# A change to a kernel

A Trainium2 kernel in raw Bass. Each change is traced through the code before it is run; then its result is given, and at the end why.

## The inputs

From the reference program:

~~~python
D_MODEL = 1024
BATCH = 1
SEQ = 512
DEPTH = 1
CHUNK = 64
N_META = 16
Q_BLOCK = 128
EPS = 1e-6
ROPE_THETA = 10000.0
CONV_W = 256
CONV_K = 3
MLA_HEADS = 8
QK_NOPE = 64
QK_ROPE = 32
QK_HEAD = QK_NOPE + QK_ROPE
V_HEAD = 64
MLA_W = MLA_HEADS * V_HEAD
Q_RANK = 256
KV_RANK = 128
RET_HEADS = 4
RET_HEAD = 64
RET_W = RET_HEADS * RET_HEAD
D_MIX = CONV_W + MLA_W + RET_W
IN_SPLITS = (CONV_W, CONV_W, CONV_W, CONV_W, Q_RANK, KV_RANK, QK_ROPE, MLA_W, RET_W, RET_W, RET_W, RET_W)
D_IN = int(np.sum(IN_SPLITS))
IN_OFFSETS = tuple(int(o) for o in np.cumsum(IN_SPLITS)[:-1])
MEM_LEN = 256
GLA_HEADS = 4
GLA_DK = D_MODEL // 8
GLA_DV = D_MODEL // 4
GLA_GATE_RANK = 16
GLA_GATE_TEMP = 16.0
GLA_CHUNK = 64
DSA_HEADS = 8
DSA_KV_HEADS = 2
DSA_HEAD_DIM = 128
IDX_HEADS = 8
IDX_DIM = 64
IDX_TOPK_MAX = 256
MEM_HEADS = 4
MEM_HEAD_DIM = D_MODEL // 4
N_GROUPS = 4
EXPERTS_PER_GROUP = 4
N_EXPERTS = N_GROUPS * EXPERTS_PER_GROUP
EXPERT_TOPK = 2
D_EXPERT = D_MODEL // 4
def setup_inputs(seed=0):
    out = dict(first_inputs(seed))
    for name, value in second_inputs(seed + 1).items():
        if name != "x":
            out[name + "_2"] = value
    return out
def setup_inputs(seed=0):
    import zlib
    import numpy as np
    out = dict(_drawn_inputs(seed))
    spreads = {}
    factors = {'conv_b': 3.946,
     'q_a_norm': 5.877,
     'kv_a_norm': 3.555,
     'q_norm': 8.0,
     'k_norm': 4.273,
     'g_mem_2': 6.32,
     'gla_norm_2': 31.957,
     'dsa_q_norm_2': 28.918,
     'dsa_k_norm_2': 26.239,
     'idx_k_norm_2': 14.692,
     'mem_q_norm_2': 8.0,
     'mem_k_norm_2': 7.805,
     'b_r1_2': 61.921,
     'b_r2_2': 56.877,
     'b_gla_a2_2': 3.387,
     'g_ffn_2': 8.0}
    for name, (base, spread) in spreads.items():
        noise = np.random.default_rng([zlib.crc32(name.encode()), seed]).standard_normal(out[name].shape)
        drawn = base * np.exp(spread * noise) if base else spread * noise
        out[name] = jnp.asarray(drawn.astype(out[name].dtype))
    for name, factor in factors.items():
        out[name] = (out[name] * factor).astype(out[name].dtype)
    return out
~~~

## The kernel

This version passes the check below. Parts that the changes do not touch are left out, as marked.

~~~python
from contextlib import ExitStack
import numpy as np
import concourse.bass as bass
from concourse import mybir
F32 = mybir.dt.float32
F32R = mybir.dt.float32r
ALU = mybir.AluOpType
ACTF = mybir.ActivationFunctionType
X = mybir.AxisListType.X
P = 128
D = 1024
KC = D // P
SEQ = 512
NT = SEQ // P
# ... lines 15 to 22 left out
MEM = 256
# ... lines 24 to 28 left out
N_EXP = 16
D_EXP = 256
# ... lines 31 to 47 left out
class Progress:
    def __init__(self, nc, ctx, engine, sections, known):
        self.sems = {s: ctx.enter_context(nc.semaphore(f"{engine}_done_{s}")) for s in sections}
        self.count = dict.fromkeys(sections, 0)
# ... lines 52 to 55 left out
    def done(self, *keys):
        self.count[self.section] += 1
        for key in keys:
            assert key not in self.at, key
            self.at[key] = (self.section, self.count[self.section])
        return self.sems[self.section], 1
    def after(self, *key):
        section, value = self.known.get(key, (self.section, 1)) if not self.ends else self.known[key]
        return self.sems[section], value
# ... lines 65 to 68 left out
    def add(name, src, cols, chunks=KC, per=2):
# ... lines 70 to 119 left out
LAST_E = (N_EXP - 2, N_EXP - 1)
# ... lines 121 to 154 left out
    order = [("mla_transposes", 0), ("mla_transposes", 1)]
# ... lines 156 to 181 left out
    for i, step in enumerate(these):
# ... lines 183 to 187 left out
def make_order():
    order = [("constants",), ("norm", "h")]
# ... lines 190 to 213 left out
    for step in [x for s in spread(steps, [[p] for p in item("gate01", "w_o01", "gate10")]) for x in s]:
# ... lines 215 to 225 left out
        steps += [[("mem_values", j - 3)] * (j >= 3) + [("mem_turn", j - 2)] * (2 <= j < n + 2) + [("mem_scores", j)] * (j < n)
                  + [("mem_turn_q", j + 2)] * (2 <= j < 6)]
    g2 = item("gate20")
    order += [x for s in spread(steps, [[p] for p in g2 if p[3] < 3]) for x in s] + [p for p in g2 if p[3] == 3]
    order += [("route_start",)] + item("w_o20", "gate21", "w_o21")
    order += [("mix", "merged")] + item("w_out20")
    last = [[("part", "w_out21", u, b) for u in range(KC // 2)] for b in range(NT)]
    order += last[0]
    order += [last[1][0], ("r_turn", 0), last[1][1], ("r_stat", 0), ("r_logits", 0)] + last[1][2:]
# ... lines 235 to 246 stand in the diff
NORMS = {"h": "ln_w", "h2": "g_mix_2", "mem": "g_mem_2"}
def program(nc, w, out, known):
    order = make_order()
    items = weight_items(w)
    units, first_unit = [], {}
    for step in order:
        if step[0] == "small" or (step[0] == "part" and step[2] == step[3] == 0):
            first_unit[step[1]] = len(units)
            units += items[step[1]]
    x_rows = nc.dram_tensor("x_rows", (N_EXP * E_ROWS, D), F32, kind="Internal").ap()
    mem_keys = nc.dram_tensor("mem_keys", (P, 8 * MEM), F32, kind="Internal").ap()
    mem_vals = nc.dram_tensor("mem_vals", (P, 2 * D), F32, kind="Internal").ap()
    y_rows = nc.dram_tensor("y_rows", (N_EXP * E_ROWS, D), F32, kind="Internal").ap()
    with ExitStack() as ctx:
# ... lines 261 to 264 left out
        def semaphore(name):
            return ctx.enter_context(nc.semaphore(name))
        ps = ctx.enter_context(nc.psum_tensor("ps", [P, 8, 512], F32))
# ... lines 268 to 275 left out
        x1 = sb("x1", [P, NT, D], 113)
# ... lines 277 to 281 left out
        ones = sb("ones", [P, 2], 131.5)
# ... lines 283 to 389 left out
        xs_over = sb("xs_over", [P, NT, D], 48)
        zeros_over = sb("zeros_over", [P, D], 64)
        xrT = sb("xrT", [P, 2, KC, P], SC + 57.5)
        RS = SC + 65.5
# ... lines 394 to 399 left out
        g8 = sb("g8", [P, KC], RS + 3)
# ... lines 401 to 409 left out
        count = sb("count", [P, 1], RS + 5.34375)
        share = sb("share", [P, 2, 4], RS + 5.375)
        rs_sq = sb("rs_sq", [P, 4, 4], RS + 5.40625)
        xe = sb("xe", [P, X_BUFS, D], 81)
        xeT = sb("xeT", [P, 2, KC, P], 93)
        ye = sb("ye", [P, 2, D], 101)
        hid = sb("hid", [P, 2, D_EXP], 109)
        e_silu = sb("e_silu", [P, 2, D_EXP], 111)
        hidT = sb("hidT", [P, 2, D_EXP], RS + 5.5)
        yg = sb("yg", [P, 2 * NT, D], SC + 33.5)
# ... lines 420 to 429 left out
        gu = [sb(f"gu{i}", [P, 2, KC, D_EXP], at) for i, at in enumerate((SC + 33.5, 48, SC + 17.5, 0, 24, SC))]
        dn = [sb(f"dn{i}", [P, 2, D], at) for i, at in enumerate((SC + 49.5, 64, 72, 16, 40, SC + 57.5))]
        bias_in = [semaphore(f"bias_in{i}") for i in range(2)]
        gla_in = semaphore("gla_in")
        mem_landed = semaphore("mem_landed")
        mem_spilled, mem_back = semaphore("mem_spilled"), semaphore("mem_back")
        route_in = semaphore("route_in")
        gu_in = [semaphore(f"gu_in{i}") for i in range(E_SETS)]
        dn_in = [semaphore(f"dn_in{i}") for i in range(E_SETS)]
        xe_in = [semaphore(f"xe_in{i}") for i in range(X_BUFS)]
        ye_out = [semaphore(f"ye_out{i}") for i in range(2)]
        scattered = semaphore("scattered")
        filled, straight = semaphore("filled"), semaphore("straight")
# ... lines 443 to 450 stand in the diff
            total[g % RAW_SLOTS] += 16 * len(pieces)
            landed.append(total[g % RAW_SLOTS])
        const_in = semaphore("const_in")
        mask_in = semaphore("mask_in")
        gains_in = [semaphore(f"gains_in{i}") for i in range(2)]
        zeroed = semaphore("zeroed")
        x_in = semaphore("x_in")
        rope_in = semaphore("rope_in")
        decay_in = semaphore("decay_in")
        stored = semaphore("stored")
        LAST = "combined"
        sections = sections_of(order)
        PE = Progress(nc, ctx, "tensor", sections, known)
        ACT = Progress(nc, ctx, "scalar", sections, known)
        DVE = Progress(nc, ctx, "vector", sections, known)
# ... lines 466 to 468 left out
        NORM_TILES = {"h": [(x1[:, t, :], xs[:, t, :], P) for t in range(NT)] + [(meta[:, :], metas[:, :], N_META)],
                      "h2": [(x1[:, t, :], xs[:, t, :], P) for t in range(NT)],
# ... lines 471 to 500 left out
                        eng.dma_start(g_rows[row:row + 1, 64 * half:64 * half + 64], w[name]).then_inc(gains_in[part], 16)
                elif name == "conv_w":
                    eng.dma_start(g_rows[row:row + 6, :], src.rearrange("j (c p) -> (j c) p", p=P)).then_inc(gains_in[part], 16)
                else:
                    n = src.shape[0] // P
                    eng.dma_start(g_rows[row:row + n, :], src.rearrange("(c p) -> c p", p=P)).then_inc(gains_in[part], 16)
        def overflow_flag(eng, name):
            register = eng.alloc_register(f"{name}_over")
# ... lines 509 to 514 stand in the diff
        def split_slot(g):
            return w_hi[:, g % SPLIT_SLOTS, :], w_lo[:, g % SPLIT_SLOTS, :]
        def split_upto(name, u, b):
            if name == "gate20":
                ends = {0: min(u + 3, KC // 2), NT - 1: u + 4}
            else:
                ends = {0: u + 3}
            return min(len(units), first_unit[name] + ends[b]) if b in ends else None
        def slot_free(g):
# ... lines 524 to 559 left out
        def item_readers(name, b):
# ... lines 561 to 593 left out
            if name.startswith("w_o"):
                return [(DVE, ("gated", int(name[3]), n, b))]
# ... lines 596 to 608 left out
        def _(sp):
            for t in range(NT):
                sp.dma_start(x1[:, t, :], w["x"][0, P * t:P * (t + 1), :]).then_inc(x_in, 16)
# ... lines 612 to 639 left out
            for g, (chunks, n, pieces) in enumerate(units):
# ... lines 641 to 645 left out
                if g in fill_at:
                    if g == fill_at[0]:
                        sp.wait_ge(zeroed, 3)
                    n_fill = N_EXP + len(LAST_E)
                    for e in range(n_fill * (g - fill_at[0]) // len(fill_at), n_fill * (g - fill_at[0] + 1) // len(fill_at)):
                        rows = x_rows[P * e:P * e + P, :] if e < N_EXP else expert_rows(y_rows, LAST_E[e - N_EXP])
# ... lines 652 to 675 left out
            for e in range(N_EXP + 1):
                if e + E_SETS < N_EXP:
                    sp.wait_ge(*PE.after("up", e))
                    load_up(sp, e + E_SETS, e % E_SETS, gu_in[e % E_SETS])
                if e + X_BUFS < N_EXP:
# ... lines 681 to 684 left out
                if e - 1 + E_SETS < N_EXP:
                    sp.wait_ge(*PE.after("down", e - 1))
                    load_down(sp, e - 1 + E_SETS, (e - 1) % E_SETS, dn_in[(e - 1) % E_SETS])
                if e - 1 in LAST_E:
                    continue
                sp.wait_ge(*ACT.after("ye", e - 1))
                sp.wait_ge(*DVE.after("ye", e - 1))
                sp.dma_start(expert_rows(y_rows, e - 1), ye[:, (e - 1) % 2, :]).then_inc(ye_out[(e - 1) % 2], 16)
            for t in range(NT):
                sp.wait_ge(*DVE.after("x", LAST, t))
                sp.dma_start(out[0, P * t:P * (t + 1), :], yg[:, 2 * t, :]).then_inc(stored, 16)
            sp.wait_ge(stored, 16 * NT)
        @block.gpsimd
        def _(pool):
            pool.memset(g_rows[:, :], 0.0).then_inc(zeroed, 1)
            pool.memset(ones[:, :], 1.0).then_inc(zeroed, 1)
# ... lines 701 to 721 left out
                pool.tensor_tensor(x3, x3, qk_gain[0:rows, 1, :].unsqueeze(1).to_broadcast([rows, MLA_H, QKH]),
                                   ALU.mult).then_inc(*POOL.done(("hn2", "k", t)))
            def scatter(ts):
                if ts[0] == 0:
                    pool.wait_ge(filled, 16 * (N_EXP + len(LAST_E)))
                for t in ts:
                    pool.wait_ge(*ACT.after("xs_ffn", t))
                    pool.wait_ge(*DVE.after("pos", t))
                    for i in range(2):
# ... lines 731 to 739 stand in the diff
                        pool.dma_start(expert_rows(x_rows, e, b), zeros_over[:, :]).then_inc(over_filled, 16)
                    pool.wait_ge(over_filled, 16 * len(OVER))
                    for t in range(NT):
                        for i in range(2):
                            pool.indirect_dma_start(x_rows, bass.IndirectOffsetOnAxis(ap=pos[:, t, i:i + 1], axis=0),
                                                    xs_over[:, t, :], None).then_inc(over_filled, 16)
                    pool.wait_ge(over_filled, 16 * (len(OVER) + 2 * NT))
                    for i in range(2):
                        pool.wait_ge(ye_out[i], 16 * (LAST_E[0] // 2))
                    for i, (e, b) in enumerate(OVER):
                        if i:
                            pool.wait_ge(over_y, 16 * i)
                        pool.dma_start(xe[:, 0, :], expert_rows(x_rows, e, b)).then_inc(over_x, 16)
# ... lines 753 to 767 stand in the diff
                for i in range(2):
                    pool.wait_ge(ye_out[i], 16 * (LAST_E[0] // 2))
                pool.wait_ge(*PE.after("down", LAST_E[0] - 2))
                for t in range(NT):
                    for i in range(2):
                        pool.indirect_dma_start(yg[:, 2 * t + i, :], None, y_rows[0:N_EXP * P, :],
                                                bass.IndirectOffsetOnAxis(ap=pos_main[:, t, i:i + 1], axis=0)).then_inc(gathered[t], 16)
            for step, *a in order:
# ... lines 776 to 778 left out
                    barrier(pool, a[0])
                    POOL.section = a[0]
                elif step == "route_start":
                    pool.wait_ge(*PE.after("m_O", NT * MEM_H - 1))
                    pool.memset(all_ones[:, :], float(N_EXP)).then_inc(*POOL.done(("all_ones",)))
                elif step == "small":
                    split_low(min(len(units), first_unit[a[0]] + 3))
                elif step == "part" and split_upto(*a):
# ... lines 787 to 792 stand in the diff
                    gather()
        n_gain_dmas = len(GAINS) // 2 + 1
        @block.tensor
        def _(pe):
            readers = {b: [] for b in range(8)}
            def claim(bank, *who):
                for engine, key in readers[bank]:
                    pe.wait_ge(*engine.after(*key))
# ... lines 801 to 1157 left out
            def r_turn(t):
# ... lines 1159 to 1161 left out
                for k in range(KC):
                    tr = pe.transpose(ps[:, 4 + k // 4, P * (k % 4):P * (k % 4) + P], x1[:, t, P * k:P * k + P], ident[:, :])
# ... lines 1164 to 1192 left out
            def x_turn(e):
                for half in range(2):
                    claim(half, (DVE, ("xeT", e, half)))
# ... lines 1196 to 1200 left out
            def up_product(bank, s, i):
                for k in range(KC):
                    mm = pe.matmul(ps[:, bank, :], xeT[:, i, k, :], gu[s][:, :, k, :], start=(k == 0), stop=(k == KC - 1))
# ... lines 1204 to 1210 left out
            def turned(i):
                for c in range(2):
                    tr = pe.transpose(ps[:, 4, P * c:P * c + P], hid[:, i, P * c:P * c + P], ident[:, :])
                return tr
            def up(e):
                pe.wait_ge(gu_in[e % E_SETS], 32 * (e // E_SETS + 1))
                claim(2 + e % 2, (ACT, ("e_silu", e)), (DVE, ("hid", e)))
                for half in range(2):
                    pe.wait_ge(*DVE.after("xeT", e, half))
                up_product(2 + e % 2, e % E_SETS, e % 2).then_inc(*PE.done(("up", e)))
            def turn(e):
                claim(4, (ACT, ("hidT", e)))
                pe.wait_ge(*DVE.after("hid", e))
                turned(e % 2).then_inc(*PE.done(("turn", e)))
            def down(e):
                pe.wait_ge(dn_in[e % E_SETS], 16 * (e // E_SETS + 1))
                claim(5, *([(DVE, ("yl", e))] if e in LAST_E else [(ACT, ("ye", e))]))
                claim(6, *([(DVE, ("yl", e))] if e in LAST_E else [(DVE, ("ye", e))]))
                pe.wait_ge(*ACT.after("hidT", e))
                down_product(e % E_SETS, e % 2).then_inc(*PE.done(("down", e)))
            def last_hot(i):
# ... lines 1232 to 1241 left out
            def last_rows():
                for i in range(2):
                    pe.wait_ge(*ACT.after("ohT", i))
                    for t in range(NT):
                        for n in range(2):
                            bank = ROW_BANKS[2 * t + n]
                            if i == 0:
                                claim(bank)
                                pe.wait_ge(*DVE.after("yl", LAST_E[0]))
                            else:
                                pe.wait_ge(*DVE.after("yl", LAST_E[1]))
                            cols = slice(512 * n, 512 * n + 512)
                            pe.matmul(ps[:, bank, :], ohT[i][:, P * t:P * t + P], yl_hi[:, i, cols], start=(i == 0), stop=False)
                            mm = pe.matmul(ps[:, bank, :], ohT[i][:, P * t:P * t + P], yl_lo[:, i, cols], start=False, stop=(i == 1))
# ... lines 1256 to 1279 stand in the diff
                claim(6, (DVE, ("lat_v",)))
                for t in range(NT):
                    for c in range(2):
                        pe.matmul(ps[:, 6, t:t + 1], cq_sq[:, c, P * t:P * t + P], ones[:, 0:1], start=(c == 0), stop=(c == 1))
                for t in range(NT):
                    pe.matmul(ps[:, 6, NT + t:NT + t + 1], ckv_sq[:, N_META + P * t:N_META + P * (t + 1)], ones[:, 0:1],
                              start=True, stop=True)
                pe.matmul(ps[0:N_META, 6, 8:9], ckv_sq[:, 0:N_META], ones[:, 0:1], start=True,
# ... lines 1288 to 1297 left out
            for step, *a in order:
# ... lines 1299 to 1364 left out
                    r_logits(*a)
                elif step == "rank":
                    rank_rows(*a)
                elif step == "x_turn":
                    x_turn(*a)
                elif step == "up":
                    up(*a)
                elif step == "turn":
# ... lines 1373 to 1378 stand in the diff
                    last_hot(*a)
                elif step == "last_rows":
                    last_rows()
                elif step == "barrier":
                    barrier(pe, a[0])
                    PE.section = a[0]
        @block.scalar
        def _(act):
# ... lines 1387 to 1401 left out
            def rsqrt_start(key, v):
# ... lines 1403 to 1406 left out
                nc.scalar.activation(v[1], v[1], ACTF.Exp, scale=-0.5).then_inc(*ACT.done(("y0", *key)))
# ... lines 1408 to 1426 left out
            def norm(name):
# ... lines 1428 to 1432 left out
                for k in range(KC):
                    act.wait_ge(*PE.after("T", name, k))
                    nc.scalar.activation(hi[:, k, off:off + n], ps[:, 4 + k % 4, 0:n], ACTF.Copy,
                                         scale=col(NORMS[name], k)).then_inc(*ACT.done(("hi", name, k)))
# ... lines 1437 to 1454 left out
            def evict(name, b):
# ... lines 1456 to 1472 left out
                elif name == "latent":
                    act.wait_ge(*PE.after("acc", name, b))
                    if b == "meta":
                        nc.scalar.activation(ckv_hi[:, 0:N_META], ps[:, 4, 0:N_META], ACTF.Copy,
                                             scale=col("kv_a_norm")).then_inc(*ACT.done(("ckv_hi", "meta")))
                        nc.scalar.activation(ckv_sq[:, 0:N_META], ps[:, 4, 0:N_META],
                                             ACTF.Square).then_inc(*ACT.done(("latent_sq", "meta")))
                    elif b == 2:
                        nc.scalar.activation(ckv_sq[:, N_META:], ps[:, 2, :], ACTF.Square).then_inc(*ACT.done(("latent_sq", 2)))
                        nc.scalar.activation(ckv_hi[:, N_META:], ps[:, 2, :], ACTF.Copy,
                                             scale=col("kv_a_norm")).then_inc(*ACT.done(("ckv_hi",)))
                    else:
                        nc.scalar.activation(cq_sq[:, b, :], ps[:, b, :], ACTF.Square).then_inc(*ACT.done(("latent_sq", b)))
                        nc.scalar.activation(cq_hi[:, b, :], ps[:, b, :], ACTF.Copy,
                                             scale=col("q_a_norm", b)).then_inc(*ACT.done(("cq_hi", b)))
                elif name.startswith("w_uq"):
# ... lines 1489 to 1491 left out
                    nc.scalar.activation(q_sb[:, b, 384 * n:384 * n + 384], ps[:, b, 0:384], ACTF.Copy,
                                         scale=ss[:, 2, b:b + 1]).then_inc(*ACT.done(("q_raw", n, b)))
                elif name.startswith("w_ukv"):
# ... lines 1495 to 1497 left out
                    nc.scalar.activation(dst[:, :, 0:QKN], src[:, :, 0:QKN], ACTF.Copy,
                                         scale=ss[0:rows, 2, NT + b:NT + b + 1]).then_inc(*ACT.done(("k_raw", n, b)))
# ... lines 1500 to 1571 left out
            def r_stat(t):
                act.wait_ge(*DVE.after("r_ss0"))
                act.wait_ge(*DVE.after("x", "w_out21", t))
                nc.scalar.activation(xs_ffn[:, t, :], x1[:, t, :], ACTF.Square,
# ... lines 1576 to 1578 left out
                nc.scalar.activation(xs_ffn[:, t, :].rearrange("r (k p) -> r k p", k=KC), x1[:, t, :].rearrange("r (p k) -> r k p", k=KC),
                                     ACTF.Copy, scale=rs_sq[:, 2, t:t + 1]).then_inc(*ACT.done(("xs_ffn", t)))
            def r_weights():
# ... lines 1582 to 1585 left out
            def up(e):
                act.wait_ge(*PE.after("up", e))
                if e >= 2:
                    act.wait_ge(*DVE.after("hid", e - 2))
                tables(SILU)
                nc.scalar.activation(e_silu[:, e % 2, :], ps[:, 2 + e % 2, 0:D_EXP], ACTF.Silu).then_inc(*ACT.done(("e_silu", e)))
            def turn(e):
                act.wait_ge(*PE.after("turn", e))
                if e >= 2:
                    act.wait_ge(*PE.after("down", e - 2))
                nc.scalar.activation(hidT[:, e % 2, :], ps[:, 4, 0:D_EXP], ACTF.Copy).then_inc(*ACT.done(("hidT", e)))
            def last_hot(i):
                act.wait_ge(*PE.after("ohT", i))
                nc.scalar.activation(ohT[i][:, :], ps[:, 7, :], ACTF.Copy).then_inc(*ACT.done(("ohT", i)))
            def down(e):
                act.wait_ge(*PE.after("down", e))
                if e in LAST_E:
                    i = LAST_E.index(e)
                    act.wait_ge(*DVE.after("slot_share", i))
                    for n in range(2):
                        nc.scalar.activation(yl_hi[:, i, 512 * n:512 * n + 512], ps[:, 5 + n, :], ACTF.Copy,
                                             scale=slot_share[:, i:i + 1]).then_inc(*ACT.done(("yl_hi", e, n)))
                    return
# ... lines 1609 to 1627 stand in the diff
                act.wait_ge(*PE.after("low_t"))
                nc.scalar.activation(low_t[:, :], ps[0:16, 6, :], ACTF.Copy).then_inc(*ACT.done(("low_t",)))
            def gla_decays(h):
                s = h % 2
                act.wait_ge(*PE.after("g_z", h))
                if h:
                    act.wait_ge(*DVE.after("g_la", h - 1))
                nc.scalar.activation(gz[:, :], ps[:, 7, :], ACTF.Identity, bias=col("b_gla_a2_2", h)).then_inc(*ACT.done(("g_z", h)))
                act.wait_ge(*ACT.after("g_z", h))
# ... lines 1637 to 1640 left out
                nc.scalar.activation(gex[:, :], gab[:, :], ACTF.Exp, scale=-1.0).then_inc(*ACT.done(("g_ex", h)))
# ... lines 1642 to 1649 left out
                nc.scalar.activation(g_ke[:, s, :], glc[:, :], ACTF.Exp, scale=k).then_inc(*ACT.done(("g_e3", h)))
                nc.scalar.activation(g_qd[:, s, :], gab[:, :], ACTF.Exp, scale=k).then_inc(*ACT.done(("g_e1", h)))
                nc.scalar.activation(g_ki[:, s, :], gab[:, :], ACTF.Exp, scale=-k).then_inc(*ACT.done(("g_e2", h)))
                nc.scalar.activation(g_dec[:, s, :], gab[:, CHUNK - 1::CHUNK], ACTF.Exp, scale=k).then_inc(*ACT.done(("g_dec", h)))
# ... lines 1654 to 1668 left out
            def mix(tag):
                for c in range(KC):
                    act.wait_ge(*PE.after("mixT", tag, c))
                    nc.scalar.activation(mix_hi[:, c, :], ps[:, 4 + c % 4, :], ACTF.Copy,
                                         scale=col("gla_norm_2", c % 2) if tag == "gla" else 1.0
                                         ).then_inc(*ACT.done(("mix_hi", tag, c)))
            def idx_key():
# ... lines 1676 to 1683 left out
                nc.scalar.activation(ikT[:, :], ps[:, 6, :], ACTF.Copy, scale=col("idx_k_norm_2")).then_inc(*ACT.done(("ikT",)))
# ... lines 1685 to 1691 left out
            def head_transposed(tag, c, dst, n, gain):
                act.wait_ge(*PE.after(tag, c))
                nc.scalar.activation(dst, ps[:, 4 + c % 4, 0:n], ACTF.Copy, scale=gain).then_inc(*ACT.done((tag, c)))
# ... lines 1695 to 1707 left out
            def dsa_scores(j):
                n = P * (j % NT + 1)
                act.wait_ge(*DVE.after("d_nmax", j))
                nc.scalar.activation(d_prob[:, j % 3, 0:n], d_prob[:, j % 3, 0:n], ACTF.Exp, bias=sm[:, 1, j:j + 1],
                                     scale=float(P) ** -0.5, accum_out=sm[:, 2, j:j + 1]).then_inc(*ACT.done(("d_exp", j)))
# ... lines 1713 to 1738 left out
            def mem_turn_q(c):
                act.wait_ge(*PE.after("mqT", c))
                nc.scalar.activation(mqT[:, c, :], ps[:, 6, :], ACTF.Copy, scale=col("mem_q_norm_2", c % 2)).then_inc(*ACT.done(("mqT", c)))
            def mem_scores(j):
# ... lines 1743 to 1745 left out
                nc.scalar.activation(m_prob[:, j % 3, :], ps[:, 4 + j % 2, 0:MEM], ACTF.Exp, bias=sm[:, 1, j:j + 1],
                                     scale=float(MEM) ** -0.5, accum_out=sm[:, 2, j:j + 1]).then_inc(*ACT.done(("m_exp", j)))
# ... lines 1748 to 1762 left out
            def route_start():
# ... lines 1764 to 1771 left out
                act.dma_start(g8[:, :], w["g_ffn_2"][0].rearrange("(p k) -> p k", k=KC)).then_inc(route_in, 16)
# ... lines 1773 to 1789 left out
            def mla_scores(j):
# ... lines 1791 to 1793 left out
                nc.scalar.activation(x, x, ACTF.Exp, bias=sm[:, 1, j:j + 1], scale=float(QKH) ** -0.5,
# ... lines 1795 to 1830 left out
            def mix_ret():
                for c in range(4, 6):
                    act.wait_ge(*PE.after("mixT", 2 + c))
                    nc.scalar.activation(mix_hi[:, 2 + c, :], ps[:, 6 + c % 2, :], ACTF.Copy,
                                         scale=col("ret_norm")).then_inc(*ACT.done(("mix_hi", 2 + c)))
            steps = {"mla_sums": mla_sums, "mla_scores": mla_scores, "mla_turn": mla_turn, "ret_start": ret_start,
                     "ret_values": ret_values, "ret_norm": ret_norm, "mix_mla": mix_mla, "mix_ret": mix_ret, "gla_low": gla_low, "gla_decays": gla_decays,
                     "gla_turn": gla_turn, "gla_values": gla_values, "mix": mix, "idx_key": idx_key,
# ... lines 1839 to 1845 stand in the diff
            for step, *a in order:
                if step == "part" and a[0].startswith("gate") and a[1] == a[2] == 0:
                    b, n = int(a[0][4]), int(a[0][5])
                    if b:
                        act.wait_ge(*DVE.after("gate_sum", b - 1, n, NT - 1))
                    else:
                        act.wait_ge(*PE.after("rel", NT - 1, IDX_H - 1))
                    c = D * b + 512 * n
# ... lines 1854 to 1886 left out
        def _(dve):
# ... lines 1888 to 1948 left out
            def evict(name, b):
# ... lines 1950 to 1982 left out
                elif name.startswith("w_out"):
                    dve.wait_ge(*PE.after("acc", name, b))
                    x = x1[:, b, 512 * n:512 * n + 512]
# ... lines 1986 to 2003 left out
                elif name.startswith("w_o"):
# ... lines 2005 to 2008 left out
                    if br == 0:
                        dve.tensor_tensor(m, ps[:, b, :], gate[:, b, :],
                                          ALU.mult).then_inc(*DVE.done(("gated", br, n, b), ("merged", br, n, b)))
                    else:
                        dve.tensor_tensor(gate[:, b, :], ps[:, b, :], gate[:, b, :],
                                          ALU.mult).then_inc(*DVE.done(("gated", br, n, b)))
                        dve.wait_ge(*DVE.after("gated", br, n, b))
# ... lines 2016 to 2172 left out
            def softmax_step(tag, j, count, largest, probs, scale):
                if j < count:
# ... lines 2175 to 2178 left out
                if j < count:
                    dve.wait_ge(*DVE.after(tag + "_max", j))
                    dve.tensor_scalar(sm[:, 1, j:j + 1], sm[:, 0, j:j + 1], scale, None,
# ... lines 2182 to 2283 left out
            def r_weights():
                link = linked("shares")
                dve.wait_ge(*PE.after("counts"))
                link(dve.tensor_reduce(count[:, :], ps[:, 6, 80:96], X, ALU.max))
                dve.tensor_scalar(over[:, :], count[:, :], float(P * N_EXP), None, ALU.is_gt).then_inc(*DVE.done(("over",)))
                link(dve.tensor_tensor(rt[:, 14, 0:4], rt[:, 14, 0:4], rt[:, 13, 0:4], ALU.subtract))
                link(dve.tensor_scalar(pmf[:, :, :], rt[:, 13:15, 0:4], float(P * N_EXP), None, ALU.is_lt))
                link(dve.scalar_tensor_tensor(pmf[:, :, :], rt[:, 13:15, 0:4], -float(LAST_E[1]), pmf[:, :, :], ALU.add, ALU.mult))
                link(dve.tensor_scalar(pmf[:, :, :], pmf[:, :, :], float(LAST_E[1]), None, ALU.add))
                dve.tensor_copy(pos_main[:, :, :].rearrange("p t i -> p i t"), pmf[:, :, :]).then_inc(*DVE.done(("pos_main",)))
                link(dve.scalar_tensor_tensor(pos_over[:, :, :].rearrange("p t i -> p i t"), rt[:, 13:15, 0:4], float(LAST_E[1]),
# ... lines 2295 to 2304 left out
                link(dve.reciprocal(share[:, 0, :], rt[:, 12, 0:4]))
                link(dve.tensor_tensor(share[:, 1, :], share[:, 0, :], rt[:, 9, 0:4], ALU.mult))
            def last_hot(i):
                if i == 0:
                    link = linked("last")
                    picks = tl[:, 8:16].rearrange("p (t e) -> p t e", e=2)
                    link(dve.tensor_tensor(tl[:, 0:4], share[:, 0, :], share[:, 1, :], ALU.subtract))
                    link(dve.tensor_scalar(picks, r_one[:, :, LAST_E[0]:], 0.0, None, ALU.is_gt))
                    link(dve.tensor_tensor(picks, picks, tl[:, 0:4].unsqueeze(2).to_broadcast([P, NT, 2]), ALU.mult))
                    link(dve.tensor_tensor(picks, picks, share[:, 1, :].unsqueeze(2).to_broadcast([P, NT, 2]), ALU.add))
                    link(dve.tensor_tensor(tl[:, 16:24].rearrange("p (t e) -> p t e", e=2), r_at[:, :, LAST_E[0]:],
                                           base16[:, LAST_E[0]:].unsqueeze(1).to_broadcast([P, NT, 2]), ALU.subtract))
# ... lines 2317 to 2323 left out
            def x_turned(i, half):
                return dve.tensor_tensor(xeT[:, i, 4 * half:4 * half + 4, :], ps[:, half, :].rearrange("p (k n) -> p k n", k=4),
                                         g8[:, 4 * half:4 * half + 4].unsqueeze(2).to_broadcast([P, 4, P]), ALU.mult)
            def gated(i, bank):
                return dve.tensor_tensor(hid[:, i, :].rearrange("r (c p) -> r p c", c=2),
                                         ps[:, bank, D_EXP:2 * D_EXP].rearrange("r (p c) -> r p c", c=2),
                                         e_silu[:, i, :].rearrange("r (p c) -> r p c", c=2), ALU.mult)
            def x_turn(e):
                for half in range(2):
                    dve.wait_ge(*PE.after("xT", e, half))
                    if e >= 2:
                        dve.wait_ge(*PE.after("up", e - 2))
                    x_turned(e % 2, half).then_inc(*DVE.done(("xeT", e, half)))
            def up(e):
                dve.wait_ge(*ACT.after("e_silu", e))
                if e >= 2:
                    dve.wait_ge(*PE.after("turn", e - 2))
                gated(e % 2, 2 + e % 2).then_inc(*DVE.done(("hid", e)))
            def down(e):
                dve.wait_ge(*PE.after("down", e))
                if e in LAST_E:
                    i = LAST_E.index(e)
                    for n in range(2):
                        cols = slice(512 * n, 512 * n + 512)
                        dve.wait_ge(*ACT.after("yl_hi", e, n))
                        lo = dve.scalar_tensor_tensor(yl_lo[:, i, cols], ps[:, 5 + n, :], slot_share[:, i:i + 1],
                                                      yl_hi[:, i, cols].bitcast(F32), ALU.mult, ALU.subtract)
                    lo.then_inc(*DVE.done(("yl", e)))
                    return
# ... lines 2353 to 2378 stand in the diff
                dve.scalar_tensor_tensor(y, y, share[:, 0, t:t + 1], x1[:, t, :], ALU.mult, ALU.add).then_inc(*DVE.done(("x", "first", t)))
                dve.wait_ge(*DVE.after("x", "first", t))
                dve.scalar_tensor_tensor(y, yg[:, 2 * t + 1, :], share[:, 1, t:t + 1], y, ALU.mult,
                                         ALU.add).then_inc(*DVE.done(("x", "second", t)))
            def last_rows():
                for t in range(NT):
                    dve.wait_ge(*DVE.after("x", "second", t))
                    for n in range(2):
                        y = yg[:, 2 * t, 512 * n:512 * n + 512]
                        dve.wait_ge(*PE.after("rows", t, n))
                        dve.tensor_tensor(y, ps[:, ROW_BANKS[2 * t + n], :], y,
                                          ALU.add).then_inc(*DVE.done(*([("x", LAST, t)] if n else [("x", "left", t)])))
# ... lines 2391 to 2521 left out
            def mix_ret():
                for c in range(4, 6):
                    dve.wait_ge(*ACT.after("mix_hi", 2 + c))
                    low_part(("mix_lo", 2 + c), mix_lo[:, 2 + c, :], ps[:, 6 + c % 2, :], mix_hi[:, 2 + c, :], col("ret_norm"))
            steps = {"top_round": top_round, "norm": norm, "norm_scale": norm_scale, "conv": conv, "latent_sums": latent_sums, "mla_sums": mla_sums,
                     "mla_norm": mla_norm, "mla_scores": mla_scores, "mla_turn": mla_turn, "mla_values": mla_values,
                     "ret_scores": ret_scores, "mla_prob": mla_prob, "ret_norm": ret_norm, "mix_mla": mix_mla, "mix_ret": mix_ret, "gla_decays": gla_decays,
                     "gla_turn": gla_turn, "gla_update": gla_update, "gla_rstd": gla_rstd, "mix": mix, "idx_key": idx_key,
# ... lines 2530 to 2536 stand in the diff
                    dve.wait_ge(*PE.after("gains"))
                    dve.tensor_copy(gains[:, :], ps[:, 7, 0:64]).then_inc(*DVE.done(("gains",)))
                    dve.wait_ge(*DVE.after("gains"))
                elif step == "part":
                    if a[0] in META_COLS and a[2] == "meta":
                        meta_add(*a[0:2])
                    elif a[1] == n_units(a[0]) - 1:
                        evict(a[0], a[2])
# ... lines 2545 to 2556 left out
                elif step == "barrier":
                    barrier(dve, a[0])
                    DVE.section = a[0]
                    if a[0] == "dsa":
                        dve.wait_ge(filled, 16 * (N_EXP + len(LAST_E)))
# ... lines 2562 to 2564 left out
        for engine, p in (("tensor", PE), ("scalar", ACT), ("vector", DVE), ("gpsimd", POOL)):
            known[engine] = p.at
            known[engine + " ends"] = p.count
def constants():
# ... lines 2569 to 2591 left out
    return {
# ... lines 2593 to 2599 left out
        "c_base": np.arange(N_EXP, dtype=f),
        "c_slots": N_EXP * np.arange(P, dtype=f),
        "c_before": N_EXP * (j < i).astype(f),
# ... lines 2603 to 2621 left out
~~~

## The check

Each version is built for the chip and then run in the instruction-level simulator with its race detector on. The run must end, and the outputs must be finite and agree with the reference within bounds. A version can fail by a data race, a semaphore race, a deadlock, NaN or inf, wrong values, a read of memory that it has not written, or a refusal by the build. The simulator fills memory that was never written with NaN and refuses most reads of bytes that still belong to an earlier tile.

## Change 1, to the kernel above

~~~diff
--- before.py
+++ after.py
@@ -235,12 +235,12 @@
     order += [last[2][0], ("r_turn", 1), last[2][1], ("r_stat", 1), ("r_logits", 1), ("route", 0)] + last[2][2:] + [("rank", 0)]
     order += [last[3][0], ("r_turn", 2), ("pos", 0), last[3][1], ("r_stat", 2), ("r_logits", 2), ("route", 1, 0)] + last[3][2:]
     order += [("r_turn", 3), ("route", 1, 1), ("rank", 1), ("pos", 1), ("r_stat", 3), ("r_logits", 3), ("route", 2), ("rank", 2), ("pos", 2)]
-    order += [("r_weights",), ("last_hot", 0), ("x_turn", 0)]
+    order += [("r_weights",), ("last_hot", 0), ("over_flag",), ("x_turn", 0)]
     for e in range(N_EXP):
         order += [("up", e)] + [("x_turn", e + 1)] * (e + 1 < N_EXP) + [("down", e - 1)] * (e > 0) + [("turn", e)]
         if e == 2:
             order += [("last_hot", 1)]
-    order += [("overflow",), ("gather",), ("add", 0), ("down", N_EXP - 1), ("add", 1), ("add", 2), ("add", 3), ("last_rows",)]
+    order += [("gather",), ("add", 0), ("down", N_EXP - 1), ("add", 1), ("add", 2), ("add", 3), ("last_rows",), ("overflow",)]
     return order
 def sections_of(order):
     return ["start"] + [step[1] for step in order if step[0] == "barrier"]
@@ -443,8 +443,8 @@
         over_start, over_filled = semaphore("over_start"), semaphore("over_filled")
         gathered = [semaphore(f"gathered{t}") for t in range(NT)]
         over_x, over_w, over_y = semaphore("over_x"), semaphore("over_w"), semaphore("over_y")
-        over_pe, over_act, over_dve = semaphore("over_pe"), semaphore("over_act"), semaphore("over_dve")
-        over_g, over_added = semaphore("over_g"), semaphore("over_added")
+        over_pe, over_act, over_hid = semaphore("over_pe"), semaphore("over_act"), semaphore("over_hid")
+        over_g, over_added, over_stored = semaphore("over_g"), semaphore("over_added"), semaphore("over_stored")
         w_landed = [semaphore(f"w_landed{i}") for i in range(RAW_SLOTS)]
         landed, total = [], [0] * RAW_SLOTS
         for g, (_, _, pieces) in enumerate(units):
@@ -509,6 +509,7 @@
             eng.wait_ge(*DVE.after("over"))
             eng.load([register], over[0:1, 0:1])
             return register
+        over_flags = {}
         OVER = [(e, b) for e in range(N_EXP) for b in range(1, E_ROWS // P)]
         def expert_rows(rows, e, b=0):
             return rows.rearrange("(r e) d -> e r d", e=N_EXP)[e, P * b:P * b + P, :]
@@ -731,9 +732,8 @@
                         pool.indirect_dma_start(x_rows, bass.IndirectOffsetOnAxis(ap=pos[:, t, i:i + 1], axis=0),
                                                 xs_ffn[:, t, :], None).then_inc(scattered, 16)
             def overflow():
-                register = overflow_flag(pool, "pool")
-                with pool.If_ne(register, 0):
-                    pool.wait_ge(*PE.after("down", N_EXP - 2))
+                with pool.If_ne(over_flags["pool"], 0):
+                    pool.wait_ge(*PE.after("rows", NT - 1, 1))
                     pool.memset(zeros_over[:, :], 0.0).then_inc(over_start, 1)
                     pool.wait_ge(over_start, NT + 1)
                     for e, b in OVER:
@@ -753,15 +753,23 @@
                         if b == 1:
                             load_up(pool, e, 4, over_w)
                             load_down(pool, e, 4, over_w)
-                        pool.wait_ge(over_dve, 3 * i + 3)
+                        pool.wait_ge(over_act, 6 * i + 3)
+                        h = hid[:, 0, :].rearrange("r (c p) -> r p c", c=2)
+                        pool.tensor_tensor(h, h, e_silu[:, 0, :].rearrange("r (p c) -> r p c", c=2), ALU.mult).then_inc(over_hid, 1)
+                        pool.wait_ge(over_act, 6 * i + 6)
                         pool.dma_start(expert_rows(y_rows, e, b), ye[:, 0, :]).then_inc(over_y, 16)
                     pool.wait_ge(over_y, 16 * len(OVER))
+                    pool.wait_ge(stored, 16 * NT)
                     for t in range(NT):
-                        if t:
-                            pool.wait_ge(over_added, 2 * t)
                         for i in range(2):
                             pool.indirect_dma_start(xs_over[:, i, :], None, y_rows,
                                                     bass.IndirectOffsetOnAxis(ap=pos_over[:, t, i:i + 1], axis=0)).then_inc(over_g, 16)
+                        for i in range(2):
+                            pool.wait_ge(over_act, 6 * len(OVER) + 2 * t + i + 1)
+                            pool.tensor_tensor(yg[:, 2 * t, :], yg[:, 2 * t, :], xs_over[:, i, :], ALU.add).then_inc(over_added, 1)
+                            pool.wait_ge(over_added, 2 * t + i + 1)
+                        pool.dma_start(out[0, P * t:P * (t + 1), :], yg[:, 2 * t, :]).then_inc(over_stored, 16)
+                    pool.wait_ge(over_stored, 16 * NT)
                 with pool.Else():
                     pool.memset(sm[0:1, 0, 0:1], 0.0).then_inc(straight, 1)
             def gather():
@@ -787,6 +795,8 @@
                     split_low(split_upto(*a))
                 elif step == "pos":
                     scatter(BLOCKS[a[0]])
+                elif step == "over_flag":
+                    over_flags["pool"] = overflow_flag(pool, "pool")
                 elif step == "overflow":
                     overflow()
                 elif step == "gather":
@@ -1256,24 +1266,20 @@
                             if i == 1:
                                 mm.then_inc(*PE.done(("rows", t, n)))
             def overflow():
-                register = overflow_flag(pe, "pe")
-                with pe.If_ne(register, 0):
-                    pe.wait_ge(*DVE.after("yl", LAST_E[0]))
+                with pe.If_ne(over_flags["pe"], 0):
+                    pe.wait_ge(*DVE.after("x", LAST, NT - 1))
                     for i, (e, b) in enumerate(OVER):
                         pe.wait_ge(over_x, 16 * (i + 1))
                         for k in range(KC):
                             tr = pe.transpose(ps[:, k // 4, P * (k % 4):P * (k % 4) + P], xe[:, 0, P * k:P * k + P], ident[:, :])
                         tr.then_inc(over_pe, 1)
-                        pe.wait_ge(over_dve, 3 * i + 1)
+                        pe.wait_ge(over_act, 6 * i + 1)
                         pe.wait_ge(over_w, 48 * (e + 1))
                         up_product(2, 4, 0).then_inc(over_pe, 1)
-                        pe.wait_ge(over_dve, 3 * i + 2)
+                        pe.wait_ge(over_hid, i + 1)
                         turned(0).then_inc(over_pe, 1)
-                        pe.wait_ge(over_act, 2 * i + 2)
+                        pe.wait_ge(over_act, 6 * i + 4)
                         down_product(4, 0).then_inc(over_pe, 1)
-                    pe.wait_ge(over_added, 2 * NT)
-                with pe.Else():
-                    pe.matmul(ps[0:1, 7, 0:1], ones[:, 0:1], ones[:, 0:1], start=True, stop=True).then_inc(straight, 1)
             def latent_sums():
                 pe.wait_ge(zeroed, 2)
                 pe.wait_ge(*ACT.after("latent_sq", "meta"))
@@ -1373,6 +1379,8 @@
                     turn(*a)
                 elif step == "down":
                     down(*a)
+                elif step == "over_flag":
+                    over_flags["pe"] = overflow_flag(pe, "pe")
                 elif step == "overflow":
                     overflow()
                 elif step == "last_hot":
@@ -1609,19 +1617,34 @@
                 if e >= 2:
                     act.wait_ge(ye_out[e % 2], 16 * (e // 2))
                 nc.scalar.activation(ye[:, e % 2, 0:512], ps[:, 5, :], ACTF.Copy).then_inc(*ACT.done(("ye", e)))
+            def over_flag():
+                over_flags["act"] = overflow_flag(act, "act")
             def overflow():
-                register = overflow_flag(act, "act")
-                with act.If_ne(register, 0):
-                    act.wait_ge(*PE.after("down", N_EXP - 2))
+                with act.If_ne(over_flags["act"], 0):
+                    act.wait_ge(*PE.after("rows", NT - 1, 1))
                     for t in range(NT):
                         nc.scalar.activation(xs_over[:, t, :].rearrange("r (k p) -> r k p", k=KC),
                                              x1[:, t, :].rearrange("r (p k) -> r k p", k=KC), ACTF.Copy,
                                              scale=rs_sq[:, 2, t:t + 1]).then_inc(over_start, 1)
                     for i in range(len(OVER)):
+                        act.wait_ge(over_pe, 4 * i + 1)
+                        for k in range(KC):
+                            turned_x = nc.scalar.activation(xeT[:, 0, k, :], ps[:, k // 4, P * (k % 4):P * (k % 4) + P], ACTF.Copy,
+                                                            scale=g8[:, k:k + 1])
+                        turned_x.then_inc(over_act, 1)
                         act.wait_ge(over_pe, 4 * i + 2)
                         nc.scalar.activation(e_silu[:, 0, :], ps[:, 2, 0:D_EXP], ACTF.Silu).then_inc(over_act, 1)
+                        nc.scalar.activation(hid[:, 0, :].rearrange("r (c p) -> r p c", c=2),
+                                             ps[:, 2, D_EXP:2 * D_EXP].rearrange("r (p c) -> r p c", c=2), ACTF.Copy).then_inc(over_act, 1)
                         act.wait_ge(over_pe, 4 * i + 3)
                         nc.scalar.activation(hidT[:, 0, :], ps[:, 4, 0:D_EXP], ACTF.Copy).then_inc(over_act, 1)
+                        act.wait_ge(over_pe, 4 * i + 4)
+                        for n in range(2):
+                            nc.scalar.activation(ye[:, 0, 512 * n:512 * n + 512], ps[:, 5 + n, :], ACTF.Copy).then_inc(over_act, 1)
+                    for t in range(NT):
+                        act.wait_ge(over_g, 32 * (t + 1))
+                        for i in range(2):
+                            nc.scalar.activation(xs_over[:, i, :], xs_over[:, i, :], ACTF.Copy, scale=share[:, i, t:t + 1]).then_inc(over_act, 1)
                 with act.Else():
                     nc.scalar.activation(e_silu[0:1, 0, 0:1], ones[0:1, 0:1], ACTF.Copy).then_inc(straight, 1)
             def gla_low():
@@ -1839,7 +1862,7 @@
                      "idx_scores": idx_scores, "dsa_prepare": dsa_prepare, "dsa_scale": dsa_scale, "dsa_scores": dsa_scores,
                      "dsa_turn": dsa_turn, "dsa_values": dsa_values, "mix_dsa": mix_dsa, "mem_prepare": mem_prepare, "mem_scale": mem_scale,
                      "mem_scores": mem_scores, "mem_turn_q": mem_turn_q, "mem_turn": mem_turn, "mem_values": mem_values, "route_start": route_start, "r_turn": r_turn, "r_stat": r_stat,
-                     "last_hot": last_hot, "r_weights": r_weights, "up": up, "turn": turn, "down": down, "overflow": overflow}
+                     "last_hot": last_hot, "over_flag": over_flag, "r_weights": r_weights, "up": up, "turn": turn, "down": down, "overflow": overflow}
             tables(LN_EXP)
             act.wait_ge(zeroed, 2)
             load_gains(act, 1)
@@ -2353,26 +2376,6 @@
                 if e >= 2:
                     dve.wait_ge(ye_out[e % 2], 16 * (e // 2))
                 dve.tensor_copy(ye[:, e % 2, 512:1024], ps[:, 6, :]).then_inc(*DVE.done(("ye", e)))
-            def overflow():
-                register = overflow_flag(dve, "dve")
-                with dve.If_ne(register, 0):
-                    for i in range(len(OVER)):
-                        dve.wait_ge(over_pe, 4 * i + 1)
-                        x_turned(0, 0)
-                        x_turned(0, 1).then_inc(over_dve, 1)
-                        dve.wait_ge(over_act, 2 * i + 1)
-                        gated(0, 2).then_inc(over_dve, 1)
-                        dve.wait_ge(over_pe, 4 * i + 4)
-                        dve.tensor_copy(ye[:, 0, 0:512], ps[:, 5, :])
-                        dve.tensor_copy(ye[:, 0, 512:1024], ps[:, 6, :]).then_inc(over_dve, 1)
-                    for t in range(NT):
-                        dve.wait_ge(over_g, 32 * (t + 1))
-                        for i in range(2):
-                            dve.scalar_tensor_tensor(x1[:, t, :], xs_over[:, i, :], share[:, i, t:t + 1], x1[:, t, :], ALU.mult,
-                                                     ALU.add).then_inc(over_added, 1)
-                            dve.wait_ge(over_added, 2 * t + i + 1)
-                with dve.Else():
-                    dve.memset(count[:, :], 0.0).then_inc(straight, 1)
             def add(t):
                 dve.wait_ge(gathered[t], 32)
                 y = yg[:, 2 * t, :]
@@ -2530,7 +2533,7 @@
                      "idx_scores": idx_scores, "dsa_scale": dsa_scale, "dsa_scores": dsa_scores,
                      "mix_dsa": mix_dsa, "mem_scale": mem_scale, "mem_scores": mem_scores,
                      "mem_values": mem_values, "r_stat": r_stat, "r_logits": r_logits, "route": route, "pos": place, "r_weights": r_weights,
-                     "x_turn": x_turn, "up": up, "down": down, "overflow": overflow, "last_hot": last_hot, "add": add, "last_rows": last_rows}
+                     "x_turn": x_turn, "up": up, "down": down, "last_hot": last_hot, "add": add, "last_rows": last_rows}
             for step, *a in order:
                 if step == "constants":
                     dve.memset(ss[:, 0:3, 0:NT + 1], 1.0).then_inc(*DVE.done(("ss0", "h")))
~~~

### Trace

1. Hunks in order.
- Order: `("over_flag",)` goes after `last_hot 0`; `("overflow",)` moves from before `gather` to the very end.
- Semaphores: `over_dve` goes; `over_hid` and `over_stored` come.
- `over_flags` dict holds registers.
- Pool: waits `rows`; multiplies `hid[:,0]` by `e_silu[:,0]`; waits `stored`; adds `xs_over` into `yg`; stores `out` again.
- PE: `over_act`/`over_hid` replace `over_dve`; the `Else` and the `over_added` wait go.
- ACT: writes `xeT`, `hid`, `ye`, and scales `xs_over`.
- DVE: `overflow` is removed, with its table entry.

2. Does the early flag load deadlock? `overflow_flag` waits `DVE.after("over")`, signalled in DVE's `r_weights`, which needs `PE.after("counts")`. In the shared order `rank 2` and `pos 2` precede `r_weights`, and `over_flag` follows it. Pool's scatters for all three `pos` steps are issued before its flag wait, so `x_turn 0` is not starved. PE, ACT and Pool each store a register under their own key before their own `overflow` reads it. DVE no longer reads the flag and has no key. The load happens earlier than before, so later reuse of `over`'s bytes is less of a threat. This closes.

3. Does a removed `over_dve` wait or DVE increment leave a waiter? Printed waits on it were in Pool (`3*i+3`) and PE (`3*i+1`, `3*i+2`); all are rewritten. PE's `over_added` wait is gone and Pool now both increments and waits it. The `straight` increment falls from four engines to two; no printed line waits on it. DVE's dictionary lacks `over_flag` and `overflow`; its dispatch lines are partly left out, but the order already holds steps such as `gather` that are absent from its dictionary and for which DVE has no work.

4. Not-taken path. Order ends `gather, add 0, down 15, add 1..3, last_rows, overflow`. Gather's waits are `ye_out[i] >= 112` and `PE.after("down", 12)`. Stores by parity are 0,2..12 and 1,3..13, seven each, 7·16 = 112. ACT's `Else` writes `e_silu[0:1,0,0:1]` after its `down 15`, which waited on PE; PE's `down 15` follows DVE `hid 15`, itself after `hid 14`, the last reader of `e_silu[:,0]`. Pool writes one cell of `sm`, as before but later. PE does nothing. SP stores each tile after `x, LAST, t`. Values on this path are unchanged.

5. Can the taken path deadlock at entry? Pool and ACT wait `rows(3,1)`, PE waits `x, LAST, 3`. DVE's last step needs `rows` and the gathers, and Pool issued the gathers before overflow. No engine's rows or adds depend on overflow work. ACT makes 4 `over_start` increments, Pool 1; Pool waits `NT + 1` = 5, all of them, so mixed sources cannot meet it early.

6. Are buffers free then? `xs_over` is 48..64 and `zeros_over` 64..68, overlapping `gu[1]`, `dn[1]`; set 4 is 24..40 and 40..48. PE's `rows` follows every up and down product; the Trainium skill's TensorE page states that matmuls complete in program order. `yg` lies at SC+33.5 to SC+65.5, and neither `gu4` nor `dn4` touches it. `xe[:,0]` was last read by `x_turn 15`, before `rows`. The locations of `yl` and `ohT` are left out, but their last readers are the `rows` products. `x1` is now read only.

7. Count ACT's `over_act` per trip: `xeT` 1, silu 1, up copy 1, `hidT` 1, `ye` 2, total 6. Trip 0: PE transposes (`over_pe` 1), ACT `xeT` (1), PE waits 1, products (`over_pe` 2), ACT 2 and 3, Pool waits 3, multiplies, `over_hid` 1, PE turns (`over_pe` 3), ACT 4, PE down waits 4 (`over_pe` 4), ACT 5, 6, Pool waits 6 and stores `ye`. Trip 1 gives 7, 9, 10, 12 against `6*i+1`, `+3`, `+4`, `+6`. The last trip ends at `6*len(OVER)`. Only ACT increments this semaphore. Eight `xeT` writes carry one increment on the last; ACT is strict FIFO in the skill's account, and the one datapath retires them in order.

8. Reuse between trips. Banks 0,1: ACT's reads are closed by PE's `6*i+1` wait. Bank 2: `over_hid` follows Pool's wait for `6*i+3`. Bank 4: `6*i+4`. Banks 5,6: the next down waits `6*(i+1)+4`, beyond `6*i+6`. `e_silu` and `hid` in trip 1 are written after `over_pe` 6, which follows the turn, which follows Pool's multiply. `ye`, `xe` and set 4 wait on `over_y >= 16*i`, passed to PE through `over_x`. For `ye` in trip 0, Pool's 112 waits precede its first `over_x` DMA, so ACT is behind them too. `over_w` gets 32 + 16 per expert against `48*(e+1)`.

9. First PSUM use: PE's wait on `x, LAST, 3` follows every DVE read of `ROW_BANKS`. ACT's `yl_hi` reads precede DVE `yl` and hence rows. No two engines meet in a bank.

10. Who writes ACT's new operands? `g8` lands by `route_in`; no ACT wait is printed here, but DVE's normal `x_turned` uses it, PE waits `xeT`, and ACT waits `rows`, so the order carries through. DVE's own `route_in` wait is left out. `share` is written in `r_weights` through `link`, before `yl` and thus before `rows`. Both are legal per-partition scales on ACT.

11. Are values the same? `xeT[:,0,k,:]` takes `ps[:, k//4, 128*(k%4)...]` times `g8[:,k]`, matching `x_turned`. Hidden layout: `hid` column c·128+p takes up column p·2+c, and Pool multiplies with `e_silu` viewed likewise. Pool touches only SBUF, which answers the ban on PSUM.

12. Final loop, t=0: two gathers reach `over_g` 32; ACT scales both in place to `6*len(OVER)+1` and `+2`; Pool waits each, adds, waits `over_added` 1, 2, then stores. t=3 ends at 128, `+8`, 8. The next gather follows `over_added`, so `xs_over` is free; the first follows `over_filled`. The first `out` store of `yg` is fenced by `stored >= 64`, closing both the `yg` write and the second store to `out`. The main term already in `yg` is `x1` plus clipped gathers plus last rows; adding shares of `pos_over` rows equals the former sum reordered.

13. Could main gathers of `y_rows[0:N_EXP*P]` meet overflow writes? Row is r·16+e; b ≥ 1 means r ≥ 128, row ≥ 2048, outside the first 2048 rows. Disjoint.

14. Residual doubt: a PE `If_ne` without `Else` closing its program, and the left-out dispatch and fill lines. No printed line makes either fail. The riskiest new access is Pool's in-place add to `yg` and second store to `out`, closed by `pool.wait_ge(stored, 16 * NT)`. With every count agreeing on both branches, the version is expected to pass.

Verdict before the run: it passes the check (chance of passing: 82 in 100).

### Result

The version passed the check. It also gave the right result on a Trainium2 chip.

## Why change 1 passed

A near version failed with a data race:

~~~text
PsumBankConflict: PSUM bank conflict (core 0): DVE READ(ps) and the earlier PE WRITE(ps) both use PSUM bank 7, partitions 0-31, and nothing orders them: the earlier instruction is PE instruction #5436 and engine DVE is only synchronized with PE instructions through #5431.
Prior Instruction I-10086 :  PE Matmult out=[dt.float32@ps_set+3584:[[4096, 1], [1, 1]]] in=[dt.float32@ones_62_set:[[2, 128], [1, 1]], dt.float32@ones_62_set:[[2, 128], [1, 1]]] start_tensor_calc=True stop_tensor_calc=True tile_size=(128, 32) tile_position=(0, 0)  update:S[straight]++1
[cut]
~~~

From that version to this one:

~~~diff
--- before.py
+++ after.py
@@ -1281,6 +1281,4 @@
                         pe.wait_ge(over_act, 6 * i + 4)
                         down_product(4, 0).then_inc(over_pe, 1)
-                with pe.Else():
-                    pe.matmul(ps[0:1, 7, 0:1], ones[:, 0:1], ones[:, 0:1], start=True, stop=True).then_inc(straight, 1)
             def latent_sums():
                 pe.wait_ge(zeroed, 2)
~~~

The easiest place to break is the path where the overflow branch is not taken. Hunk 1 of the change puts `("overflow",)` after `("last_rows",)`. PE may reach it while DVE is still executing `dve.tensor_tensor(y, ps[:, ROW_BANKS[2 * t + n], :], y, ALU.add)`.

The near version kept `pe.matmul(ps[0:1, 7, 0:1], ...)` in `pe.Else()`. Its message names exactly that write: `update:S[straight]++1`, offset 3584 = 7·512, so bank 7. The reader is DVE, synchronized with PE only through #5431, while the write is #5436. The DVE read is likely the `last_rows` addition, since `ROW_BANKS` is not printed.

In the kernel before the change the same matmul stood ahead of `gather`. DVE waited for a later `PE.after("rows", t, n)`, and the Trainium skill says matmuls complete in program order, so that wait covered it.

Here the `Else` is gone, so PE's overflow step touches no PSUM on this path. On the taken path, `pe.wait_ge(*DVE.after("x", LAST, NT - 1))` puts the transposes after the last read. That path's ordering rests on the code.

The rule comes from the message and the skill's PSUM page: two engines must not access one bank and quadrant unordered.

The trace in hindsight. The forecast was right. Step 4 decided it with "PE does nothing" on the untaken path, and step 9 closed the taken path with the wait on `x, LAST, 3`. Neither step said why the removed `Else` matters: at the new end of the order its bank 7 write would race DVE's reads. Step 14 named the addition to `yg` as riskiest instead and treated the missing `Else` only as a doubt, which the result settles. Step 7's "the one datapath retires them in order" is a guess, since the skill supports only strict FIFO for that queue. Steps 3, 6 and 10 rest partly on left-out lines: DVE dispatch, the place of `yl`, DVE's `route_in` wait.

To carry over. When a conditional step moves to the end of an order, check the untaken branch's placeholder instructions too: a PSUM write that a later semaphore wait used to cover can land beside another engine's final reads of that bank.
